# A change to a kernel

A Trainium2 kernel in Tile for eight cores. Each change is traced through the code before it is run; then its result is given, and at the end why.

## The inputs

From the reference program:

~~~python
D_MODEL = 1024
BATCH = 1
SEQ = 1024
DEPTH = 1
CHUNK = 64
D_MIX = D_MODEL
D_CONV = D_MIX // 2
CONV_GROUPS = 8
CONV_WIDTH = 31
HEAD_DIM = 64
N_HEADS = (D_MIX - D_CONV) // HEAD_DIM
N_KV = 2
GROUP = N_HEADS // N_KV
WINDOW = 128
WINDOW_CHUNKS = WINDOW // CHUNK
IN_COLS = 2 * D_CONV + N_HEADS * HEAD_DIM + 2 * N_KV * HEAD_DIM
N_EXPERTS = 32
TOP_K = 4
D_FF = D_MODEL
SWIGLU_LIMIT = 7.0
SWIGLU_ALPHA = 1.702
EXPERT_BLOCK = 128
EPS = 1e-5
kernel_name = "hybrid_conformer_swa_sink_moe_block"
_drawn_inputs = setup_float32
def setup_float32(seed: int = 0) -> dict:
    key = jax.random.key(0)
    ks = jax.random.split(key, 20)
    f32 = jnp.float32
    nrm = lambda k, shape, s: jax.random.normal(k, shape, f32) * s
    return {
        "x": nrm(ks[0], (BATCH, SEQ, D_MODEL), 1.0),
        "norm1_g": 1.0 + nrm(ks[1], (D_MODEL,), 0.02),
        "w_in": nrm(ks[2], (D_MODEL, IN_COLS), D_MODEL ** -0.5),
        "conv_w": nrm(ks[3], (CONV_WIDTH, D_CONV), CONV_WIDTH ** -0.5),
        "conv_b": nrm(ks[4], (D_CONV,), 0.02),
        "conv_ln_g": 1.0 + nrm(ks[5], (D_CONV,), 0.02),
        "conv_ln_b": nrm(ks[6], (D_CONV,), 0.02),
        "q_norm_g": 1.0 + nrm(ks[7], (HEAD_DIM,), 0.02),
        "k_norm_g": 1.0 + nrm(ks[8], (HEAD_DIM,), 0.02),
        "sinks": nrm(ks[9], (N_HEADS,), 1.0),
        "w_out": nrm(ks[10], (D_MIX, D_MODEL), D_MIX ** -0.5),
        "norm2_g": 1.0 + nrm(ks[11], (D_MODEL,), 0.02),
        "router_w": nrm(ks[12], (D_MODEL, N_EXPERTS), D_MODEL ** -0.5),
        "router_b": nrm(ks[13], (N_EXPERTS,), 0.01),
        "w1": nrm(ks[14], (N_EXPERTS, D_MODEL, 2 * D_FF), D_MODEL ** -0.5),
        "b1": nrm(ks[15], (N_EXPERTS, 2 * D_FF), 0.02),
        "w2": nrm(ks[16], (N_EXPERTS, D_FF, D_MODEL), D_FF ** -0.5),
        "b2": nrm(ks[17], (N_EXPERTS, D_MODEL), 0.02),
    }
def setup_float32(seed=0):
    import zlib
    import numpy as np
    out = dict(_drawn_inputs(seed))
    spreads = {}
    factors = {'q_norm_g': 6.055, 'k_norm_g': 3.577, 'sinks': 4.121, 'b1': 5.498, 'b2': 6.289}
    for name, (base, spread) in spreads.items():
        noise = np.random.default_rng([zlib.crc32(name.encode()), seed]).standard_normal(out[name].shape)
        drawn = base * np.exp(spread * noise) if base else spread * noise
        out[name] = __import__('jax').numpy.asarray(drawn.astype(out[name].dtype))
    for name, factor in factors.items():
        out[name] = (out[name] * factor).astype(out[name].dtype)
    return out
def setup_inputs():
    return {k: jnp.asarray(v).astype(jnp.bfloat16) for k, v in setup_float32(0).items()}
~~~

## The kernel

This version passes the check below. Parts that the changes do not touch are left out, as marked.

~~~python
import numpy as np
import ml_dtypes
import concourse.bass as bass
from concourse import mybir
from concourse.libnrt import PhysicalAddress, get_dma_mask_from_physical
from concourse.replica_groups import logical_to_physical_core_id
BF = mybir.dt.bfloat16
F32 = mybir.dt.float32
U32 = mybir.dt.uint32
I32 = mybir.dt.int32
ET = mybir.EngineType
AF = mybir.ActivationFunctionType
OP = mybir.AluOpType
AX = mybir.AxisListType
GROUPS = [list(range(8))]
EPS = 1e-5
W = 32
NE = 4
def input_shard_spec():
    return {}
def kernel(tc, ins, outs):
    nc = tc.nc
    out = outs[0]
    PS = bass.MemoryType.PSUM
    V, S, P, T, G = nc.vector, nc.scalar, nc.sync, nc.tensor, nc.gpsimd
# ... lines 26 to 41 left out
    with ExitStack() as es:
        big = es.enter_context(tc.tile_pool(name="big", bufs=1))
        wk = es.enter_context(tc.tile_pool(name="wk", bufs=1))
        pa = es.enter_context(tc.tile_pool(name="pa", bufs=5, space=PS))
        pcp = es.enter_context(tc.tile_pool(name="pcp", bufs=1, space=PS))
        pt = es.enter_context(tc.tile_pool(name="pt", bufs=2, space=PS))
        def bank():
            return pa.tile([128, 512], F32, name="bank")
        def tbank():
            return pt.tile([128, 1024], BF, name="tbank")
        es.enter_context(tc.manual_schedule(engines={ET.PE, ET.Activation, ET.DVE, ET.SP}))
        front = es.enter_context(ExitStack())
        front.enter_context(tc.manual_schedule(engines={ET.Pool}))
# ... lines 55 to 57 left out
        F = 2 * K48
        D = 3 * K48
        M = 3 * K48 + 32768
        r0 = [R0]
        def early(shape, dtype, name):
            n = int(np.prod(shape[1:])) * (4 if dtype in (F32, U32, I32) else 2)
            t = big.tile(shape, dtype, name=name, offset=r0[0])
            r0[0] += (n + 31) // 32 * 32
            assert r0[0] <= R0 + 8192
            return t
        xb = big.tile([128, 1024], BF, name="xb", offset=M)
        xa = big.tile([128, 1024], BF, name="xa", offset=F + 30720)
        w_qkv = [big.tile([128, 2, 768], BF, name=f"w_qkv{i}", offset=F + 3072 * i) for i in range(4)]
        w_cv = [big.tile([128, 4, 1024], BF, name=f"w_cv{i}", offset=F + 12288 + 8192 * i) for i in range(2)]
        w_o = [big.tile([128, 4, 1024], BF, name=f"w_o{i}", offset=F + 32768 + 8192 * i) for i in range(2)]
        win = ins["w_in"].rearrange("(k p) f -> p k f", p=128)
        wout = ins["w_out"].rearrange("(k p) f -> p k f", p=128)
        cb = wk.tile([128, 512], BF, name="cb")
        ident, tri, iota, ones = cb[:, 0:128], cb[:, 128:256], cb[:, 256:288], cb[:, 384:512]
# ... lines 77 to 79 left out
        S.dma_start(out=cb[:], in_=c_bf[:])
        S.dma_start(out=w_qkv[0][:], in_=win[:, 0:2, 1024:1792])
        S.dma_start(out=rowsA[0:8, :], in_=ins["norm1_g"][:].rearrange("(r c) -> r c", c=128))
        S.dma_start(out=rowsB[:], in_=ins["conv_w"][:, :].flatten().rearrange("(r c) -> r c", c=128))
        P.dma_start(out=xb[:], in_=ins["x"][0, bass.ds(pid * 128, 128), :])
        hoff = (pid * 128 + 960) % 1024
        P.dma_start(out=xa[0:64, :], in_=ins["x"][0, bass.ds(hoff, 64), :])
        P.dma_start(out=xa[64:128, :], in_=ins["x"][0, bass.ds(pid * 128, 64), :])
        flag = wk.tile([64, 1], F32, name="flag")
# ... lines 89 to 91 left out
        P.dma_start(out=flag[:], in_=c_fl[bass.ds(pid, 1), :, :].rearrange("o p f -> (o p) f"))
        P.dma_start(out=mrow[:], in_=c_mk[bass.ds(pid, 1), :])
        for i in range(2):
            P.dma_start(out=w_cv[i][:], in_=win[:, 4 * i:4 * i + 4, 0:1024])
        G.dma_start(out=rowsA[8:16, :], in_=ins["norm2_g"][:].rearrange("(r c) -> r c", c=128))
        G.dma_start(out=rowsA[16:80, :], in_=ins["b1"][bass.ds(pidg * 4, 4), :].rearrange("e (r c) -> (e r) c", c=128))
        G.dma_start(out=rowsA[80:81, 0:64], in_=ins["q_norm_g"][:].rearrange("(r c) -> r c", r=1))
        G.dma_start(out=rowsA[81:82, 0:64], in_=ins["k_norm_g"][:].rearrange("(r c) -> r c", r=1))
# ... lines 100 to 105 left out
        G.dma_start(out=cvb[:], in_=ins["conv_b"][:].rearrange("(r c) -> r c", r=1))
        lngb = big.tile([128, 2, 512], BF, name="lngb", offset=M + 14336)
        G.dma_start(out=lngb[:, 0, :], in_=ins["conv_ln_g"][:].rearrange("(r c) -> r c", r=1).partition_broadcast(128))
        G.dma_start(out=lngb[:, 1, :], in_=ins["conv_ln_b"][:].rearrange("(r c) -> r c", r=1).partition_broadcast(128))
        rwt = early([128, 8, 32], BF, "rwt")
        G.dma_start(out=rwt[:], in_=ins["router_w"].rearrange("(k p) f -> p k f", p=128))
        rbt = early([128, 32], BF, "rbt")
        G.dma_start(out=rbt[:], in_=ins["router_b"][:].rearrange("(r c) -> r c", r=1).partition_broadcast(128))
        b2t = big.tile([32, 1024], BF, name="b2t", offset=M + 16384)
        G.dma_start(out=b2t[:], in_=ins["b2"][:, :])
# ... lines 116 to 118 left out
        for e in range(NE):
            base = (e % 3) * K48
            w1t.append([big.tile([128, 2048], BF, name=f"w1_{e}_{k}", offset=base + 4096 * k) for k in range(8)])
            w2t.append([big.tile([128, 2, 1024], BF, name=f"w2_{e}_{k}", offset=base + 32768 + 4096 * k) for k in range(4)])
        gate = [None]
        def gated(load):
            if gate[0] is not None:
                tc.add_manual_dep(load.ins, gate[0].ins.name,
                                  mybir.DependencyInfo(mybir.DependencyClass.Sync, mybir.DependencyReason.DATA),
                                  reason="the exchange goes before the later experts' weights")
        def load_w1(e, ks=range(8)):
            src1 = ins["w1"][bass.ds(pid * 4 + e, 1)].rearrange("o (k p) f -> p (o k) f", p=128)
            for k in ks:
                gated(P.dma_start(out=w1t[e][k][:], in_=src1[:, k, :]))
        def load_w2(e):
            src2 = ins["w2"][bass.ds(pid * 4 + e, 1)].rearrange("o (k p) f -> p (o k) f", p=128)
            for k in range(4):
                gated(P.dma_start(out=w2t[e][k][:], in_=src2[:, 2 * k:2 * k + 2, :]))
        load_w1(0)
        load_w2(0)
        load_w1(1, range(4))
        nhalf = wk.tile([128, 16], F32, name="nhalf")
        V.memset(nhalf[:], -0.5)
        onesf = big.tile([128, 128], F32, name="onesf", offset=D + 32256)
        V.memset(onesf[:], 1.0)
        identf = early([128, 128], F32, "identf")
        V.tensor_copy(identf[:], ident)
        oi = wk.tile([1, 9, 4], I32, name="oi")
        V.memset(oi[:], 0)
        xls, xgs, sgs = [], [], []
        for lst, nme in ((xls, "xl"), (xgs, "xg"), (sgs, "sg")):
            for i in range(3 if nme == "xl" else 2):
                t = wk.tile([128, 256], BF, name=f"{nme}{i}")
                V.memset(t[:], 0.0)
                lst.append(t)
        yc = wk.tile([128, 2, 4, 256], BF, name="yc")
        V.memset(yc[:], 0.0)
        vA = wk.tile([128, 82], F32, name="vA")
        vB = early([128, 124], BF, "vB")
        g1m = wk.tile([128, 8], F32, name="g1m")
        uh = big.tile([128, 8, 192], BF, name="uh", offset=R1)
        ul = big.tile([128, 8, 192], BF, name="ul", offset=R1 + 3072)
        uc = big.tile([128, 8, 160], BF, name="uc", offset=R1 + 6144)
        junk = big.tile([128, 1024], BF, name="junk", offset=F + 28672)
# ... lines 163 to 173 left out
        tg = pcp.tile([128, 512], F32, name="pc")
        T.matmul(tg[:, 0:8], lhsT=rowsA[0:8, :], rhs=ident[0:8, 0:8], start=True, stop=True)
        V.tensor_scalar(out=g1m[:], in0=tg[:, 0:8], scalar1=-1.0, scalar2=None, op0=OP.add)
# ... lines 177 to 181 left out
        S.activation(out=uh[:, :, 0:64], in_=t3, func=AF.Copy)
        g1b = g1m[:].unsqueeze(2)
        V.tensor_tensor(out=ul[:, 0:4, 64:192], in0=uh[:, 0:4, 64:192], in1=g1b[:, 0:4].to_broadcast([128, 4, 128]), op=OP.mult)
        V.tensor_tensor(out=ul[:, 4:8, 64:192], in0=uh[:, 4:8, 64:192], in1=g1b[:, 4:8].to_broadcast([128, 4, 128]), op=OP.mult)
        V.tensor_tensor(out=ul[:, :, 0:64], in0=uh[:, :, 0:64], in1=g1b.to_broadcast([128, 8, 64]), op=OP.mult)
        V.tensor_copy(vB[:], tb1[:, 512:636])
        V.tensor_tensor(out=uc[:], in0=uh[:, :, 32:192], in1=ul[:, :, 32:192], op=OP.add)
        e2 = wk.tile([128, 2], F32, name="e2")
        ms = wk.tile([128, 2], F32, name="ms")
        rab = wk.tile([128, 2], F32, name="rab")
        for i, src in ((1, xb), (0, xa)):
            S.activation(out=junk[:], in_=src[:], func=AF.Square, accum_out=ms[:, i:i + 1])
        V.tensor_scalar(out=ms[:], in0=ms[:], scalar1=1.0 / 1024, scalar2=EPS, op0=OP.mult, op1=OP.add)
        V.tensor_scalar(out=e2[:], in0=ms[:], scalar1=64 * EPS, scalar2=None, op0=OP.mult)
        G.tensor_tensor(out=rab[:], in0=ms[:], in1=nhalf[:, 0:2], op=OP.pow)
        ra, rb = rab[:, 0:1], rab[:, 1:2]
        diag = big.tile([128, 4, 31, 128], BF, name="diag", offset=D)
# ... lines 199 to 202 left out
        def taps(eng, ct, t0):
            tn = min(4, 31 - t0)
            if eng is S:
                for t in range(t0, t0 + tn):
                    S.activation(out=diag[:, ct, t, :], in_=ident, func=AF.Copy, scale=vBf[:, t * 4 + ct:t * 4 + ct + 1])
                return
            eng.tensor_tensor(out=diag[:, ct, t0:t0 + tn, :], in0=ident.unsqueeze(1).to_broadcast([128, tn, 128]),
                              in1=vB3[:, ct, t0:t0 + tn].unsqueeze(2).to_broadcast([128, tn, 128]), op=OP.mult)
        dgb = big.tile([128, 128], F32, name="dgb", offset=D + 31744)
# ... lines 212 to 218 left out
        V.tensor_scalar(out=dgb[:], in0=identf[:], scalar1=rb, scalar2=0.5, op0=OP.mult, op1=OP.mult)
        V.tensor_scalar(out=dga[:], in0=identf[0:64, 0:64], scalar1=ra[0:64, :], scalar2=0.5, op0=OP.mult, op1=OP.mult)
        V.tensor_scalar(out=dga[:], in0=dga[:], scalar1=flag[:], scalar2=None, op0=OP.mult)
# ... lines 222 to 227 left out
        for c in range(4):
            for grp in range(2):
                for i, u in enumerate((uh, ul)):
                    for kk in range(2):
                        k = 2 * c + kk
                        f = dict(start=(i == 0 and k == 0), stop=(i == 1 and k == 7))
                        if grp == 0:
                            T.matmul(pskB[:, 0:256], lhsT=u[:, k, 64:192], rhs=w_qkv[c][:, kk, 512:768], **f)
                            T.matmul(pskA[:, 0:256], lhsT=u[:, k, 0:128], rhs=w_qkv[c][:, kk, 512:768], **f)
                        else:
                            T.matmul(psq[:, 0:512], lhsT=u[:, k, 64:192], rhs=w_qkv[c][:, kk, 0:512], **f)
        tbv = tbank()
        T.transpose(tbv[:, 0:82], rowsA[:], ident[0:82, 0:82])
        V.tensor_copy(vA[:], tbv[:, 0:82])
        g2T = vA[:, 8:16]
        gqk = wk.tile([64, 1], F32, name="gqk")
        V.tensor_scalar(out=gqk[:], in0=vA[0:64, 80:81], scalar1=vA[0:64, 81:82], scalar2=8.0, op0=OP.mult, op1=OP.mult)
        sinkf = early([128, 4], F32, "sinkf")
        V.tensor_copy(sinkf[:], sinkr[:])
        b1l = wk.tile([128, 64], F32, name="b1l")
        V.tensor_scalar(out=b1l[:], in0=vA[:, 16:80], scalar1=1.0, scalar2=None, op0=OP.add)
        pb = pcp.tile([128, 512], F32, name="pc")
        T.matmul(pb[:, 32:160], lhsT=onesf[:], rhs=dgb[:], start=True, stop=True)
        T.matmul(pb[:, 0:32], lhsT=onesf[0:64, :], rhs=dga[:, 32:64], start=True, stop=True)
        rbh = early([128, 160], F32, "rbh")
        S.activation(out=rbh[:], in_=pb[:, 0:160], func=AF.Copy)
        ssq = wk.tile([128, 12], F32, name="ssq")
        sq = big.tile([128, 512], F32, name="sq", offset=M + 12288)
        sq2 = big.tile([128, 256], F32, name="sq2", offset=R1 + 15104)
        rq = wk.tile([128, 12], F32, name="rq")
        qn = big.tile([128, 8, 64], F32, name="qn", offset=R1 + 9984)
        kn = big.tile([128, 2, 2, 64], F32, name="kn", offset=R1 + 12032)
        S.activation(out=sq2[:, 0:128], in_=pskA[:, 0:128], func=AF.Square)
        S.activation(out=sq2[:, 128:256], in_=pskB[:, 0:128], func=AF.Square)
        V.tensor_reduce(out=ssq[:, 8:12], in_=sq2[:].rearrange("p (h d) -> p h d", d=64), axis=AX.X, op=OP.add)
        k3 = ssq[:, 8:12].rearrange("p (i g) -> p i g", i=2)
        V.tensor_tensor(out=k3, in0=k3, in1=e2[:].unsqueeze(2).to_broadcast([128, 2, 2]), op=OP.add)
        G.tensor_tensor(out=rq[:, 8:12], in0=ssq[:, 8:12], in1=nhalf[:, 0:4], op=OP.pow)
        S.activation(out=sq[:], in_=psq[:, 0:512], func=AF.Square)
        V.tensor_reduce(out=ssq[:, 0:8], in_=sq[:].rearrange("p (h d) -> p h d", d=64), axis=AX.X, op=OP.add)
        V.tensor_scalar(out=ssq[:, 0:8], in0=ssq[:, 0:8], scalar1=e2[:, 1:2], scalar2=None, op0=OP.add)
        G.tensor_tensor(out=rq[:, 0:8], in0=ssq[:, 0:8], in1=nhalf[:, 0:8], op=OP.pow)
        for p in onG[9:]:
            taps(G, *p)
        vv = []
        for i, (ps, r) in enumerate(((pskA, ra), (pskB, rb))):
            t = early([128, 2, 2, 64], BF, f"v{i}")
            S.activation(out=t[:], in_=ps[:, 128:256].rearrange("p (g d) -> p g d", g=2).unsqueeze(2).to_broadcast([128, 2, 2, 64]),
                         func=AF.Copy, scale=r)
            vv.append(t)
        for i, ps in enumerate((pskA, pskB)):
            V.tensor_tensor(out=kn[:, i], in0=ps[:, 0:128].rearrange("p (h d) -> p h d", d=64),
                            in1=rq[:, 8 + 2 * i:10 + 2 * i].unsqueeze(2).to_broadcast([128, 2, 64]), op=OP.mult)
        z = big.tile([128, 4, 160], BF, name="z", offset=R1 + 8704)
        kT = big.tile([64, 2, 2, 128], F32, name="kT", offset=R1 + 4096)
        qT = big.tile([64, 2, 8, 64], F32, name="qT", offset=R1)
        rb2 = rbh[:].unsqueeze(1).to_broadcast([128, 2, 160])
        gss = [big.tile([128, 2, 160], F32, name=f"gs{cp}", offset=F + 9216 + 1280 * cp) for cp in range(2)]
        def conv_in(cp):
            pv, pg = bank(), bank()
            for part, ps in ((1, pg), (0, pv)):
                for c2 in range(2):
                    col = part * 512 + (cp * 2 + c2) * 128
                    for k in range(8):
                        T.matmul(ps[:, c2 * 160:(c2 + 1) * 160], lhsT=w_cv[k // 4][:, k % 4, col:col + 128], rhs=uc[:, k, :],
                                 start=(k == 0), stop=(k == 7))
            return pv, pg
        def gate_a(cp, pg):
            V.tensor_tensor(out=gss[cp][:], in0=pg[:, 0:320].rearrange("p (c t) -> p c t", c=2), in1=rb2, op=OP.mult)
            S.activation(out=gss[cp][:], in_=gss[cp][:], func=AF.Tanh)
        def gate_b(cp, pv):
            V.scalar_tensor_tensor(out=gss[cp][:], in0=gss[cp][:], scalar=1.0, in1=rb2, op0=OP.add, op1=OP.mult)
            V.tensor_tensor(out=z[:, cp * 2:cp * 2 + 2, :], in0=gss[cp][:], in1=pv[:, 0:320].rearrange("p (c t) -> p c t", c=2), op=OP.mult)
        pv0, pg0 = conv_in(0)
        gate_a(0, pg0)
        V.tensor_tensor(out=qn[:], in0=psq[:, 0:512].rearrange("p (h d) -> p h d", d=64),
                        in1=rq[:, 0:8].unsqueeze(2).to_broadcast([128, 8, 64]), op=OP.mult)
# ... lines 305 to 309 left out
        S.activation(out=kT[:].rearrange("p a g c -> p (a g c)"), in_=tk[0:64, 0:512], func=AF.Copy, scale=gqk[:])
        for hh in range(2):
# ... lines 312 to 322 left out
        mx = wk.tile([128, 2, 4], F32, name="mx")
        nmx = wk.tile([128, 2, 4], F32, name="nmx")
        den = wk.tile([128, 2, 4], F32, name="den")
        esk = wk.tile([128, 2, 4], F32, name="esk")
        ex = big.tile([128, 2, 4, 128], BF, name="ex", offset=R1 + 13056)
        pn = big.tile([128, 2, 4, 128], BF, name="pn", offset=R1 + 6144)
        pT = big.tile([128, 2, 4, 128], BF, name="pT", offset=R1 + 9984)
        mixT = big.tile([128, 8, 128], BF, name="mixT", offset=M + 2048)
# ... lines 331 to 348 left out
        V.tensor_tensor(out=rwf[:], in0=rwt[:], in1=g2T.unsqueeze(2).to_broadcast([128, 8, 32]), op=OP.mult)
# ... lines 350 to 353 left out
        st = wk.tile([128, 4, 6], F32, name="st")
        mv = wk.tile([128, 2], F32, name="mv")
        rl = wk.tile([128, 1], F32, name="rl")
        pc = pcp.tile([128, 512], F32, name="pc")
        def conv(ct):
            acc = pc[:, ct * 128:(ct + 1) * 128] if ct < 3 else pc3[:, 0:128]
            T.matmul(acc, lhsT=ones[0:1, :], rhs=cvb[:, ct * 128:(ct + 1) * 128], start=True, stop=False)
            for tap in range(31):
                T.matmul(acc, lhsT=z[:, ct, 2 + tap:130 + tap], rhs=diag[:, ct, tap, :],
                         start=False, stop=(tap == 30))
# ... lines 364 to 374 left out
        V.bn_stats(out=st[:, 3, :], in_=pc3[:, 0:128])
        V.bn_aggr(out=mv[:], in_=st[:])
        V.tensor_scalar(out=rl[:], in0=mv[:, 1:2], scalar1=EPS, scalar2=None, op0=OP.add)
        G.tensor_tensor(out=rl[:], in0=rl[:], in1=nhalf[:, 0:1], op=OP.pow)
# ... lines 379 to 393 left out
        y1 = big.tile([128, 512], F32, name="y1", offset=F)
        th = big.tile([128, 512], F32, name="th", offset=F + 2048)
        zs = big.tile([128, 512], BF, name="zs", offset=F + 4096)
        hv = [(slice(0, 384), pc[:, 0:384]), (slice(384, 512), pc3[:, 0:128])]
        for v_, src in hv:
            V.scalar_tensor_tensor(out=y1[:, v_], in0=src, scalar=mv[:, 0:1], in1=lngb[:, 0, v_], op0=OP.subtract, op1=OP.mult)
        hv = [slice(0, 256), slice(256, 512)]
        for v_ in hv:
            V.scalar_tensor_tensor(out=y1[:, v_], in0=y1[:, v_], scalar=rl[:], in1=lngb[:, 1, v_], op0=OP.mult, op1=OP.add)
            S.activation(out=th[:, v_], in_=y1[:, v_], func=AF.Tanh, scale=0.5)
        for i, v_ in enumerate(hv):
            V.scalar_tensor_tensor(out=zs[:, v_], in0=th[:, v_], scalar=1.0, in1=y1[:, v_], op0=OP.add, op1=OP.mult)
            tbz = tbank()
            for c2 in range(2):
                ct = 2 * i + c2
                T.transpose(tbz[:, c2 * 128:(c2 + 1) * 128], zs[:, ct * 128:(ct + 1) * 128], ident)
            S.activation(out=mixT[:, 2 * i:2 * i + 2, :].rearrange("p a b -> p (a b)"), in_=tbz[:, 0:256], func=AF.Copy, scale=0.5)
        for k in range(4):
            for n in range(2):
                T.matmul(ph[n][:], lhsT=mixT[:, k, :], rhs=w_o[0][:, k, n * 512:(n + 1) * 512], start=False, stop=(k == 3))
        h = big.tile([128, 1024], F32, name="h", offset=M + 4096)
        hT = big.tile([128, 8, 128], F32, name="hT", offset=F + 5120)
        vn = big.tile([128, 1024], BF, name="vn", offset=M + 8192)
        vcols = [slice(0, 512), slice(512, 768), slice(768, 1024)]
        vall = [big.tile([128, 8, v_.stop - v_.start], BF, name=f"vall{v_.start}", offset=D + 16 * v_.start) for v_ in vcols]
        msg = wk.tile([128, 32], BF, name="msg")
        msga = wk.tile([128, 8, 32], BF, name="msga")
        front.close()
        gb = es.enter_context(ExitStack())
        cc = gb.enter_context(tc.collective(replica_groups=GROUPS, shared_outs=[t[:] for t in vall] + [msga[:]], sems=4))
        def to_all(i, dst, src):
            inc = cc.remote_dma_broadcast_einops(dst, src, remote_sem=cc.sems[i], repeat="R p f -> S p R f")
            cc.wait_inc(cc.sems[i], inc, acquire=[dst])
        ss2 = wk.tile([128, 2], F32, name="ss2")
        r2 = wk.tile([128, 1], F32, name="r2")
        for n in range(2):
            V.tensor_copy(h[:, n * 512:(n + 1) * 512], ph[n][:])
            m = 1 - n
            S.activation(out=junk[:, m * 512:(m + 1) * 512], in_=ph[m][:], func=AF.Square, accum_out=ss2[:, m:m + 1])
        V.tensor_tensor(out=r2[:], in0=ss2[:, 0:1], in1=ss2[:, 1:2], op=OP.add)
        V.tensor_scalar(out=r2[:], in0=r2[:], scalar1=1.0 / 1024, scalar2=EPS, op0=OP.mult, op1=OP.add)
        G.tensor_tensor(out=r2[:], in0=r2[:], in1=nhalf[:, 0:1], op=OP.pow)
        for n in range(2):
            ps = bank()
            for k in range(4):
                T.transpose(ps[:, k * 128:(k + 1) * 128], h[:, (n * 4 + k) * 128:(n * 4 + k + 1) * 128], identf[:])
            dst = hT[:, n * 4:(n + 1) * 4, :].rearrange("p a b -> p (a b)")
            if n == 0:
                V.tensor_copy(dst, ps[:])
                V.tensor_scalar(out=vn[:, 0:512], in0=h[:, 0:512], scalar1=r2[:], scalar2=None, op0=OP.mult)
            else:
                S.activation(out=dst, in_=ps[:], func=AF.Copy)
                S.activation(out=vn[:, 512:1024], in_=h[:, 512:1024], func=AF.Copy, scale=r2[:])
        for i in range(2):
            to_all(i, vall[i][:], vn[:, vcols[i]])
        pl = bank()
        for k in range(8):
            T.matmul(pl[:, 0:32], lhsT=hT[:, k, :], rhs=rwf[:, k, :], start=(k == 0), stop=(k == 7))
        lg = early([128, 32], F32, "lg")
        V.scalar_tensor_tensor(out=lg[:], in0=pl[:, 0:32], scalar=r2[:], in1=rbt[:], op0=OP.mult, op1=OP.add)
        m8 = early([128, 8], F32, "m8")
        V.max(out=m8[:], in_=lg[:])
        i8 = early([128, 8], U32, "i8")
        V.max_index(out=i8[:], in_max=m8[:], in_values=lg[:])
        i8f = early([128, 8], F32, "i8f")
        V.tensor_copy(i8f[:], i8[:])
        oh = early([128, 32, 4], F32, "oh")
        V.tensor_tensor(out=oh[:], in0=iota.unsqueeze(2).to_broadcast([128, 32, 4]),
                        in1=i8f[:, 0:4].unsqueeze(1).to_broadcast([128, 32, 4]), op=OP.is_equal)
        mskb = early([128, 32], BF, "mskb")
        with nc.allow_low_precision("0 or 1"):
            V.tensor_reduce(out=mskb[:], in_=oh[:], axis=AX.X, op=OP.add)
        pr = bank()
        T.matmul(pr[:, 0:32], lhsT=tri, rhs=mskb[:], start=True, stop=True)
        rk = early([128, 32], F32, "rk")
        V.tensor_scalar(out=rk[:], in0=mskb[:], scalar1=-1000.0, scalar2=1000.0, op0=OP.mult, op1=OP.add)
        gate[0] = V.tensor_tensor(out=msg[:], in0=rk[:], in1=pr[:, 0:32], op=OP.add)
        to_all(3, msga[:], msg[:])
        to_all(2, vall[2][:], vn[:, vcols[2]])
        gb.close()
        ge = early([128, 32], F32, "ge")
        nm = wk.tile([128, 1], F32, name="nm")
        V.tensor_scalar(out=nm[:], in0=m8[:, 0:1], scalar1=-1.0, scalar2=None, op0=OP.mult)
        S.activation(out=ge[:], in_=lg[:], func=AF.Exp, bias=nm[:])
        gm = early([128, 32], F32, "gm")
        gs = wk.tile([128, 1], F32, name="gsum")
        V.scalar_tensor_tensor(out=gm[:], in0=ge[:], scalar=1.0, in1=mskb[:], op0=OP.mult, op1=OP.mult, accum_out=gs[:])
        V.reciprocal(out=gs[:], in_=gs[:])
        gt = wk.tile([128, 32], BF, name="gt")
        V.tensor_scalar(out=gt[:], in0=gm[:], scalar1=gs[:], scalar2=None, op0=OP.mult)
        XC = 3 * K48 + 16384
        spot = [XC]
        def late(shape, dtype, name):
            n = int(np.prod(shape[1:])) * (4 if dtype in (F32, U32, I32) else 2)
            t = big.tile(shape, dtype, name=name, offset=spot[0])
            spot[0] += (n + 31) // 32 * 32
            assert spot[0] <= XC + 16384
            return t
        key = late([1, 32], F32, "key")
        pcnt = bank()
        T.matmul(pcnt[0:1, 0:32], lhsT=ones[:, 0:1], rhs=mskb[:], start=True, stop=True)
        V.scalar_tensor_tensor(out=key[:], in0=pcnt[0:1, 0:32], scalar=float(W), in1=cb[0:1, 257:289], op0=OP.is_gt, op1=OP.mult)
        top = late([1, 16], F32, "top")
        ov = late([1, 18], I32, "ov")
        V.max(out=top[:, 0:8], in_=key[:])
        V.tensor_copy(ov[:, 0:1], top[:, 0:1])
        worst = nc.values_load(ov[0:1, 0:1], min_val=0, max_val=32, skip_runtime_bounds_check_because="1 + an expert's index, or 0")
        WX = 128 - W
        with tc.If(worst > 0):
# ... lines 503 to 510 left out
            with tc.For_i(0, times, 1) as it:
# ... lines 512 to 514 left out
                wa = [big.tile([128, 2048], BF, name=f"wa{k}", offset=F + 4096 * k) for k in range(8)]
                wb = [big.tile([128, 2, 1024], BF, name=f"wb{k}", offset=F + 32768 + 4096 * k) for k in range(4)]
                b1r = late([16, 128], BF, "b1r")
                P.dma_start(out=b1r[:], in_=ins["b1"][bass.ds(ex_, 1), :].rearrange("o (r c) -> (o r) c", c=128))
                srca = ins["w1"][bass.ds(ex_, 1)].rearrange("o (k p) f -> p (o k) f", p=128)
                srcb = ins["w2"][bass.ds(ex_, 1)].rearrange("o (k p) f -> p (o k) f", p=128)
                for k in range(8):
                    P.dma_start(out=wa[k][:], in_=srca[:, k, :])
                for k in range(4):
                    P.dma_start(out=wb[k][:], in_=srcb[:, 2 * k:2 * k + 2, :])
                tb = tbank()
                T.transpose(tb[:, 0:16], b1r[:], ident[0:16, 0:16])
                b1x = late([128, 16], F32, "b1x")
                V.tensor_copy(b1x[:], tb[:, 0:16])
                V.tensor_scalar(out=b1x[:, 8:16], in0=b1x[:, 8:16], scalar1=1.0, scalar2=None, op0=OP.add)
                pk = late([128, WX], BF, "pk")
                V.tensor_tensor(out=pk[:], in0=cb[:, 256 + W:384], in1=msg[:, bass.ds(ex_, 1)].to_broadcast([128, WX]), op=OP.is_equal)
                pkg = late([128, WX], BF, "pkg")
                V.tensor_tensor(out=pkg[:], in0=pk[:], in1=gt[:, bass.ds(ex_, 1)].to_broadcast([128, WX]), op=OP.mult)
                xx = late([128, 8, WX], BF, "xx")
                for hh in range(2):
                    ps = bank()
                    for k in range(4):
                        T.matmul(ps[:, k * WX:(k + 1) * WX], lhsT=vn[:, (hh * 4 + k) * 128:(hh * 4 + k + 1) * 128], rhs=pk[:], start=True, stop=True)
                    V.tensor_tensor(out=xx[:, hh * 4:hh * 4 + 4, :], in0=ps[:, 0:4 * WX].rearrange("p (k w) -> p k w", k=4),
                                    in1=g2T[:, hh * 4:hh * 4 + 4].unsqueeze(2).to_broadcast([128, 4, WX]), op=OP.mult)
                ax = late([128, 8, WX], BF, "ax")
                xgx, xlx, sgx = (late([128, WX], BF, n_) for n_ in ("xgx", "xlx", "sgx"))
                for j in range(8):
                    ps = bank()
                    for part in range(2):
                        for k in range(8):
                            T.matmul(ps[:, part * 256:part * 256 + WX], lhsT=wa[k][:, part * 1024 + j * 128:part * 1024 + (j + 1) * 128],
                                     rhs=xx[:, k, :], start=(k == 0), stop=(k == 7))
                    V.tensor_scalar(out=xgx[:], in0=ps[:, 0:WX], scalar1=b1x[:, j:j + 1], scalar2=7.0, op0=OP.add, op1=OP.min)
                    S.activation(out=sgx[:], in_=xgx[:], func=AF.Sigmoid, scale=1.702)
                    V.tensor_scalar(out=xlx[:], in0=ps[:, 256:256 + WX], scalar1=b1x[:, 8 + j:9 + j], scalar2=8.0, op0=OP.add, op1=OP.min)
                    V.scalar_tensor_tensor(out=xlx[:], in0=xlx[:], scalar=-6.0, in1=xgx[:], op0=OP.max, op1=OP.mult)
                    V.tensor_tensor(out=ax[:, j, :], in0=sgx[:], in1=xlx[:], op=OP.mult)
                tb = tbank()
                T.transpose(tb[0:WX, 0:128], pkg[:], ident)
                ct_ = late([WX, 128], BF, "ct_")
                S.activation(out=ct_[:], in_=tb[0:WX, 0:128], func=AF.Copy)
                yx = late([WX, 1024], BF, "yx")
                for n in range(2):
                    ps = bank()
                    for j in range(8):
                        T.matmul(ps[0:WX, :], lhsT=ax[:, j, :], rhs=wb[j // 2][:, j % 2, n * 512:(n + 1) * 512], start=(j == 0), stop=(j == 7))
                    S.activation(out=yx[:, n * 512:(n + 1) * 512], in_=ps[0:WX, :], func=AF.Copy)
                    ps = bank()
                    T.matmul(ps[:], lhsT=ct_[:], rhs=yx[:, n * 512:(n + 1) * 512], start=True, stop=True)
                    V.tensor_tensor(out=h[:, n * 512:(n + 1) * 512], in0=ps[:], in1=h[:, n * 512:(n + 1) * 512], op=OP.add)
        load_w1(1, range(4, 8))
        load_w2(1)
        load_w1(2)
        load_w2(2)
        sel = big.tile([128, 32, W], BF, name="sel", offset=M + 10240)
        V.tensor_tensor(out=sel[:], in0=iota.unsqueeze(1).to_broadcast([128, 32, W]),
                        in1=msg[:].unsqueeze(2).to_broadcast([128, 32, W]), op=OP.is_equal)
        cT = big.tile([128, 8, 8, 16], BF, name="cT", offset=M + 2048)
        sel4 = sel[:].rearrange("p (R e) (h r) -> p h e R r", e=4, h=2)
        gth3 = gt[:].rearrange("p (R e) -> p e R", e=4)
        for hh in range(2):
            V.tensor_tensor(out=cT[:, hh * 4:(hh + 1) * 4, :, :], in0=sel4[:, hh],
                            in1=gth3.unsqueeze(3).to_broadcast([128, 4, 8, 16]), op=OP.mult)
        cmb = big.tile([128, 8, 128], BF, name="cmb", offset=M)
        tb = tbank()
        for f in range(8):
            T.transpose(tb[:, f * 128:(f + 1) * 128], cT[:, f, :, :].rearrange("p a b -> p (a b)"), ident)
        S.activation(out=cmb[:].rearrange("p a b -> p (a b)"), in_=tb[:], func=AF.Copy)
        gT = wk.tile([32, 128], BF, name="gT")
        tb = tbank()
        T.transpose(tb[0:32, 0:128], gt[:], ident)
        S.activation(out=gT[:], in_=tb[0:32, 0:128], func=AF.Copy)
        xc = [big.tile([128, 8, 256], BF, name=f"xc{e}", offset=XC + 4096 * e) for e in range(NE)]
        actc = big.tile([128, 8, 256], BF, name="actc", offset=M + 8192)
        ys = big.tile([128, 2, 4, 2, 8, 16], BF, name="ys", offset=M + 12288)
        for e in range(NE):
            V.memset(xc[e][:, :, 0:16], 0.0)
        mlt = wk.tile([128, 8, 4], BF, name="mlt")
        pick = wk.tile([128, NE, 8, W], BF, name="pick")
        def own(n, e=0):
            return msga[:, :, bass.ds(pidv * 4 + e, n)]
        def offsets():
            V.tensor_scalar(out=mlt[:], in0=own(4), scalar1=float(W), scalar2=None, op0=OP.is_lt)
            po = bank()
            for s in range(8):
                T.matmul(po[0:1, 4 * s:32].rearrange("p (a b) -> p a b", b=4), lhsT=ones[:, 0:1],
                         rhs=mlt[:, s, :].unsqueeze(1).to_broadcast([128, 8 - s, 4]), start=(s == 0), stop=(s == 7))
            V.tensor_copy(oi[:, 1:8, :].rearrange("p a b -> p (a b)"), po[0:1, 0:28])
            V.tensor_scalar(out=oi[:, 8, :], in0=po[0:1, 28:32], scalar1=16.0, scalar2=None, op0=OP.max)
        def pick_one(e):
            V.tensor_tensor(out=pick[:, e], in0=iota.unsqueeze(1).to_broadcast([128, 8, W]),
                            in1=own(1, e).to_broadcast([128, 8, W]), op=OP.is_equal)
        bounds = dict(min_val=0, max_val=256 - W, skip_runtime_bounds_check_because="sums of at most 7 counts clamped to 32")
        nb = dict(min_val=16, max_val=256, skip_runtime_bounds_check_because="sum of 8 counts clamped to 32")
        PEt, At, Vt = ET.PE, ET.Activation, ET.DVE
        offs, sr = {}, {}
        ysends = []
        def dyn(ap, et, e):
            return ap.shape_from_register(sr[et, e])
        def load_offs(e):
            _, offs[e] = nc.values_load_multi_w_load_instructions(oi[0:1, 0:8, e], engines=[Vt], **bounds)
        def vtok(s, k):
            i = 0 if k < 4 else k // 2 - 1
            c = k * 128 - vcols[i].start
            return vall[i][:, s, c:c + 128]
        def gather_mm(e, s0):
            ps = bank()
            for i in range(2):
                for k in range(8):
                    T.matmul(ps[:, i * 256 + k * 32:i * 256 + (k + 1) * 32], lhsT=vtok(s0 + i, k),
                             rhs=pick[:, e, s0 + i, :], start=True, stop=True)
            return ps
        def gather_out(e, s0, ps):
            for i in range(2):
                V.tensor_tensor(out=xc[e][:, :, bass.ds(offs[e][s0 + i], W)], in0=ps[:, i * 256:(i + 1) * 256].rearrange("p (k w) -> p k w", k=8),
                                in1=g2T.unsqueeze(2).to_broadcast([128, 8, W]), op=OP.mult)
        def spread(e, half, srcs):
            for s in srcs:
                V.tensor_copy(ys[:, half, :, :, s, :],
                              yc[:, half, :, bass.ds(offs[e][s], W)].rearrange("p k (h r) -> p k h r", h=2))
        def w1_mm(e, j):
            ps = bank()
            for part in range(2):
                col = part * 1024 + j * 128
                for k in range(8):
                    T.matmul(dyn(ps[:, part * 256:(part + 1) * 256], PEt, e), lhsT=w1t[e][k][:, col:col + 128],
                             rhs=dyn(xc[e][:, k, :], PEt, e), start=(k == 0), stop=(k == 7))
            return ps
        def act_a(e, j, ps):
            bc = 16 + e * 16 + j
            V.tensor_scalar(out=dyn(xgs[j % 2][:], Vt, e), in0=dyn(ps[:, 0:256], Vt, e), scalar1=vA[:, bc:bc + 1], scalar2=7.0, op0=OP.add, op1=OP.min)
            S.activation(out=dyn(xls[j % 3][:], At, e), in_=dyn(ps[:, 256:512], At, e), func=AF.Identity, bias=b1l[:, e * 16 + 8 + j:e * 16 + 9 + j])
        def act_b(e, j):
            xl, xg, sg = xls[j % 3], xgs[j % 2], sgs[j % 2]
            S.activation(out=sg[:], in_=xg[:], func=AF.Sigmoid, scale=1.702)
            V.tensor_scalar(out=xl[:], in0=xl[:], scalar1=8.0, scalar2=-6.0, op0=OP.min, op1=OP.max)
            V.tensor_tensor(out=xl[:], in0=xl[:], in1=xg[:], op=OP.mult)
        def act_c(e, j):
            V.tensor_tensor(out=actc[:, j, :], in0=sgs[j % 2][:], in1=xls[j % 3][:], op=OP.mult)
        def give_back(e, cols=slice(0, 1024), sem=None):
            sem = cc.sems[e if sem is None else sem]
            inc = cc.remote_dma_broadcast_einops(yr[e][:, :, cols], ysends[e][:, :, cols], remote_sem=sem,
                                                 rearrange="R (S r) f c -> S (R r) f c")
            cc.wait_inc(sem, inc, acquire=[yr[e][:, :, cols]])
        if True:
            offsets()
            pick_one(0)
            load_offs(0)
            for eng, et in ((V, Vt), (T, PEt), (S, At)):
                _, nv = nc.values_load_multi_w_load_instructions(oi[0:1, 8, :], engines=[et], **nb)
                for e in range(NE):
                    eng.move_shape([eng.shape_register(e)], [[(1, nv[e])]])
# ... lines 669 to 674 left out
            def w2_piece(e, p):
                ps = bank()
                for i in range(2):
                    d = 2 * p + i
# ... lines 679 to 684 left out
                if et == Vt:
                    V.tensor_copy(dst, src)
                else:
                    S.activation(out=dst, in_=src, func=AF.Copy)
            def rows(e, half):
                if half == 0:
                    ysends.append(big.tile([128, 2, 1024], BF, name=f"ysend{e}", offset=XC + 4096 * e))
                tb = tbank()
                for hh in range(2):
                    for k in range(4):
                        T.transpose(tb[:, hh * 512 + k * 128:hh * 512 + (k + 1) * 128],
                                    ys[:, half, k, hh].rearrange("p s r -> p (s r)"), ident)
                S.activation(out=ysends[e][:, :, half * 512:(half + 1) * 512], in_=tb[:].rearrange("p (h c) -> p h c", h=2), func=AF.Copy)
            yr = []
            for e in range(NE):
                for j in range(8):
                    ps = w1_mm(e, j)
                    act_a(e, j, ps)
                    if j > 0:
                        act_b(e, j - 1)
                    if j > 1:
                        act_c(e, j - 2)
                    if j < 2 and e > 0:
                        spread(e - 1, 1, range(4 * j, 4 * j + 4))
                    if j == 1 and e + 1 < NE:
                        pick_one(e + 1)
                    if j == 2 and e + 1 < NE:
                        load_offs(e + 1)
                act_b(e, 7)
                act_c(e, 6)
                act_c(e, 7)
                if e > 0:
                    rows(e - 1, 0)
                    rows(e - 1, 1)
                gps = [gather_mm(e + 1, 2 * i) for i in range(4)] if e + 1 < NE else []
                for p in range(4):
                    if gps:
                        gather_out(e + 1, 2 * p, gps[p])
# ... lines 723 to 728 left out
                if e == 1:
                    every = [big.tile([128, 8, 512], BF, name=f"every{n}", offset=K48 + 16384 + 8192 * n) for n in range(2)]
                    yr = [big.tile([128, 2, 1024], BF, name=f"yr{i}", offset=K48 + 4096 * i) for i in range(NE)]
                if e == 2:
                    rb = es.enter_context(ExitStack())
                    cc = rb.enter_context(tc.collective(replica_groups=GROUPS, shared_outs=[t[:] for t in yr + every], sems=7))
                    give_back(0)
                    give_back(1)
                if e == 3:
                    give_back(2)
            spread(3, 1, range(8))
            for half in range(2):
                rows(3, half)
                give_back(3, slice(half * 512, (half + 1) * 512), 3 + half)
        outv = out[0].rearrange("(r p) f -> p r f", p=128)
        pf = [bank(), bank()]
        obs = []
        for n in range(2):
            T.matmul(pf[n][:], lhsT=gT[:], rhs=b2t[:, n * 512:(n + 1) * 512], start=True, stop=False)
            for e in range(3):
                for hh in range(2):
                    T.matmul(pf[n][:], lhsT=cmb[:, hh * 4 + e, :], rhs=yr[e][:, hh, n * 512:(n + 1) * 512], start=False, stop=False)
        for n in range(2):
            for hh in range(2):
                T.matmul(pf[n][:], lhsT=cmb[:, hh * 4 + 3, :], rhs=yr[3][:, hh, n * 512:(n + 1) * 512], start=False, stop=(hh == 1))
            ob = big.tile([128, 512], BF, name=f"ob{n}", offset=3 * K48 + 1024 * n)
            V.tensor_tensor(out=ob[:], in0=pf[n][:], in1=h[:, n * 512:(n + 1) * 512], op=OP.add)
            obs.append(ob)
            for arm in tc.SwitchCoreId([ET.Pool], n=128):
                rank = arm.logical % 8
                first = arm.logical - rank
                if rank:
                    pa_ = logical_to_physical_core_id(first, 0)
                    to = PhysicalAddress.from_phys(pa_, node_id=arm.node_id_4)
                    cc.remote_dma(every[n][:, rank, :], ob[:], remote_sem=cc.sems[5 + n], pid=to.pnc, routing_id=to.rid,
                                  dma_engine_mask=get_dma_mask_from_physical(arm.pa.phys, to.phys))
                else:
                    total = sum(get_dma_mask_from_physical(logical_to_physical_core_id(first + r, 0), arm.pa.phys).bit_count()
                                for r in range(1, 8))
                    cc.wait_inc(cc.sems[5 + n], total, acquire=[every[n][:]])
        rb.close()
        with tc.If(pid == 0):
# ... lines 771 to 774 left out
~~~

## The check

Each version is built for the chip and then run in the instruction-level simulator with its race detector on. The run must end, and the outputs must be finite and agree with the reference within bounds. A version can fail by a data race, a semaphore race, a deadlock, NaN or inf, wrong values, a read of memory that it has not written, or a refusal by the build. The simulator fills memory that was never written with NaN and refuses most reads of bytes that still belong to an earlier tile. Tile gives a tile its slot at its first write; tiles of one tag take their slots in the order in which the code first writes them, while other ready work may be reordered; a deadlock over slots is found when the kernel is built. The race detector takes semaphore waits and drains, with what follows from them, as order. Queue order serves between TensorE's matmuls and transposes, except in the row-tile case below; on another engine it does not order a compute instruction's write after an earlier compute instruction's read, whatever the distance. It also counts as data races, when nothing orders them, two engines on one PSUM bank and 32-partition quadrant, reads included; two matmuls from different row tiles of one tiling mode into one bank and quadrant; and two Pool instructions in which different Q7 cores both read or both write the same 16 partitions, the cores being counted from each operand's start partition. A wait on an engine's compute instruction covers its earlier compute instructions. Most reads of SBUF or PSUM bytes last written under another tensor's name are refused, padding included.

## Change 1, to the kernel above

~~~diff
--- before.py
+++ after.py
@@ -134,6 +134,8 @@
             src2 = ins["w2"][bass.ds(pid * 4 + e, 1)].rearrange("o (k p) f -> p (o k) f", p=128)
             for k in range(4):
                 gated(P.dma_start(out=w2t[e][k][:], in_=src2[:, 2 * k:2 * k + 2, :]))
+        g2b = big.tile([128, 1024], BF, name="g2b", offset=M + 12288)
+        P.dma_start(out=g2b[:], in_=ins["norm2_g"][:].rearrange("(r c) -> r c", r=1).partition_broadcast(128))
         load_w1(0)
         load_w2(0)
         load_w1(1, range(4))
@@ -252,7 +254,7 @@
         rbh = early([128, 160], F32, "rbh")
         S.activation(out=rbh[:], in_=pb[:, 0:160], func=AF.Copy)
         ssq = wk.tile([128, 12], F32, name="ssq")
-        sq = big.tile([128, 512], F32, name="sq", offset=M + 12288)
+        sq = big.tile([128, 512], F32, name="sq", offset=M + 10240)
         sq2 = big.tile([128, 256], F32, name="sq2", offset=R1 + 15104)
         rq = wk.tile([128, 12], F32, name="rq")
         qn = big.tile([128, 8, 64], F32, name="qn", offset=R1 + 9984)
@@ -418,12 +420,11 @@
         vall = [big.tile([128, 8, v_.stop - v_.start], BF, name=f"vall{v_.start}", offset=D + 16 * v_.start) for v_ in vcols]
         msg = wk.tile([128, 32], BF, name="msg")
         msga = wk.tile([128, 8, 32], BF, name="msga")
-        front.close()
         gb = es.enter_context(ExitStack())
         cc = gb.enter_context(tc.collective(replica_groups=GROUPS, shared_outs=[t[:] for t in vall] + [msga[:]], sems=4))
+        to_wait = []
         def to_all(i, dst, src):
-            inc = cc.remote_dma_broadcast_einops(dst, src, remote_sem=cc.sems[i], repeat="R p f -> S p R f")
-            cc.wait_inc(cc.sems[i], inc, acquire=[dst])
+            to_wait.append((cc.sems[i], cc.remote_dma_broadcast_einops(dst, src, remote_sem=cc.sems[i], repeat="R p f -> S p R f"), dst))
         ss2 = wk.tile([128, 2], F32, name="ss2")
         r2 = wk.tile([128, 1], F32, name="r2")
         for n in range(2):
@@ -440,10 +441,10 @@
             dst = hT[:, n * 4:(n + 1) * 4, :].rearrange("p a b -> p (a b)")
             if n == 0:
                 V.tensor_copy(dst, ps[:])
-                V.tensor_scalar(out=vn[:, 0:512], in0=h[:, 0:512], scalar1=r2[:], scalar2=None, op0=OP.mult)
             else:
                 S.activation(out=dst, in_=ps[:], func=AF.Copy)
-                S.activation(out=vn[:, 512:1024], in_=h[:, 512:1024], func=AF.Copy, scale=r2[:])
+            v_ = slice(n * 512, (n + 1) * 512)
+            V.scalar_tensor_tensor(out=vn[:, v_], in0=h[:, v_], scalar=r2[:], in1=g2b[:, v_], op0=OP.mult, op1=OP.mult)
         for i in range(2):
             to_all(i, vall[i][:], vn[:, vcols[i]])
         pl = bank()
@@ -470,6 +471,8 @@
         gate[0] = V.tensor_tensor(out=msg[:], in0=rk[:], in1=pr[:, 0:32], op=OP.add)
         to_all(3, msga[:], msg[:])
         to_all(2, vall[2][:], vn[:, vcols[2]])
+        for sem, inc, dst in to_wait:
+            cc.wait_inc(sem, inc, acquire=[dst])
         gb.close()
         ge = early([128, 32], F32, "ge")
         nm = wk.tile([128, 1], F32, name="nm")
@@ -536,8 +539,7 @@
                     ps = bank()
                     for k in range(4):
                         T.matmul(ps[:, k * WX:(k + 1) * WX], lhsT=vn[:, (hh * 4 + k) * 128:(hh * 4 + k + 1) * 128], rhs=pk[:], start=True, stop=True)
-                    V.tensor_tensor(out=xx[:, hh * 4:hh * 4 + 4, :], in0=ps[:, 0:4 * WX].rearrange("p (k w) -> p k w", k=4),
-                                    in1=g2T[:, hh * 4:hh * 4 + 4].unsqueeze(2).to_broadcast([128, 4, WX]), op=OP.mult)
+                    V.tensor_copy(xx[:, hh * 4:hh * 4 + 4, :], ps[:, 0:4 * WX].rearrange("p (k w) -> p k w", k=4))
                 ax = late([128, 8, WX], BF, "ax")
                 xgx, xlx, sgx = (late([128, WX], BF, n_) for n_ in ("xgx", "xlx", "sgx"))
                 for j in range(8):
@@ -564,6 +566,7 @@
                     ps = bank()
                     T.matmul(ps[:], lhsT=ct_[:], rhs=yx[:, n * 512:(n + 1) * 512], start=True, stop=True)
                     V.tensor_tensor(out=h[:, n * 512:(n + 1) * 512], in0=ps[:], in1=h[:, n * 512:(n + 1) * 512], op=OP.add)
+        front.close()
         load_w1(1, range(4, 8))
         load_w2(1)
         load_w1(2)
@@ -575,17 +578,8 @@
         sel4 = sel[:].rearrange("p (R e) (h r) -> p h e R r", e=4, h=2)
         gth3 = gt[:].rearrange("p (R e) -> p e R", e=4)
         for hh in range(2):
-            V.tensor_tensor(out=cT[:, hh * 4:(hh + 1) * 4, :, :], in0=sel4[:, hh],
+            G.tensor_tensor(out=cT[:, hh * 4:(hh + 1) * 4, :, :], in0=sel4[:, hh],
                             in1=gth3.unsqueeze(3).to_broadcast([128, 4, 8, 16]), op=OP.mult)
-        cmb = big.tile([128, 8, 128], BF, name="cmb", offset=M)
-        tb = tbank()
-        for f in range(8):
-            T.transpose(tb[:, f * 128:(f + 1) * 128], cT[:, f, :, :].rearrange("p a b -> p (a b)"), ident)
-        S.activation(out=cmb[:].rearrange("p a b -> p (a b)"), in_=tb[:], func=AF.Copy)
-        gT = wk.tile([32, 128], BF, name="gT")
-        tb = tbank()
-        T.transpose(tb[0:32, 0:128], gt[:], ident)
-        S.activation(out=gT[:], in_=tb[0:32, 0:128], func=AF.Copy)
         xc = [big.tile([128, 8, 256], BF, name=f"xc{e}", offset=XC + 4096 * e) for e in range(NE)]
         actc = big.tile([128, 8, 256], BF, name="actc", offset=M + 8192)
         ys = big.tile([128, 2, 4, 2, 8, 16], BF, name="ys", offset=M + 12288)
@@ -614,7 +608,7 @@
         def dyn(ap, et, e):
             return ap.shape_from_register(sr[et, e])
         def load_offs(e):
-            _, offs[e] = nc.values_load_multi_w_load_instructions(oi[0:1, 0:8, e], engines=[Vt], **bounds)
+            _, offs[e] = nc.values_load_multi_w_load_instructions(oi[0:1, 0:8, e], engines=[Vt, At], **bounds)
         def vtok(s, k):
             i = 0 if k < 4 else k // 2 - 1
             c = k * 128 - vcols[i].start
@@ -628,8 +622,11 @@
             return ps
         def gather_out(e, s0, ps):
             for i in range(2):
-                V.tensor_tensor(out=xc[e][:, :, bass.ds(offs[e][s0 + i], W)], in0=ps[:, i * 256:(i + 1) * 256].rearrange("p (k w) -> p k w", k=8),
-                                in1=g2T.unsqueeze(2).to_broadcast([128, 8, W]), op=OP.mult)
+                dst, src = xc[e][:, :, bass.ds(offs[e][s0 + i], W)], ps[:, i * 256:(i + 1) * 256].rearrange("p (k w) -> p k w", k=8)
+                if s0 % 4 == 0:
+                    V.tensor_copy(dst, src)
+                else:
+                    S.activation(out=dst, in_=src, func=AF.Copy)
         def spread(e, half, srcs):
             for s in srcs:
                 V.tensor_copy(ys[:, half, :, :, s, :],
@@ -650,6 +647,8 @@
             xl, xg, sg = xls[j % 3], xgs[j % 2], sgs[j % 2]
             S.activation(out=sg[:], in_=xg[:], func=AF.Sigmoid, scale=1.702)
             V.tensor_scalar(out=xl[:], in0=xl[:], scalar1=8.0, scalar2=-6.0, op0=OP.min, op1=OP.max)
+        def act_m(e, j):
+            xl, xg = xls[j % 3], xgs[j % 2]
             V.tensor_tensor(out=xl[:], in0=xl[:], in1=xg[:], op=OP.mult)
         def act_c(e, j):
             V.tensor_tensor(out=actc[:, j, :], in0=sgs[j % 2][:], in1=xls[j % 3][:], op=OP.mult)
@@ -657,7 +656,10 @@
             sem = cc.sems[e if sem is None else sem]
             inc = cc.remote_dma_broadcast_einops(yr[e][:, :, cols], ysends[e][:, :, cols], remote_sem=sem,
                                                  rearrange="R (S r) f c -> S (R r) f c")
-            cc.wait_inc(sem, inc, acquire=[yr[e][:, :, cols]])
+            return lambda: cc.wait_inc(sem, inc, acquire=[yr[e][:, :, cols]])
+        wmb = bank()
+        for i in range(10):
+            T.matmul(wmb[:], lhsT=ident, rhs=cb[:], start=True, stop=True)
         if True:
             offsets()
             pick_one(0)
@@ -704,6 +706,8 @@
                         act_b(e, j - 1)
                     if j > 1:
                         act_c(e, j - 2)
+                    if j > 0:
+                        act_m(e, j - 1)
                     if j < 2 and e > 0:
                         spread(e - 1, 1, range(4 * j, 4 * j + 4))
                     if j == 1 and e + 1 < NE:
@@ -712,7 +716,18 @@
                         load_offs(e + 1)
                 act_b(e, 7)
                 act_c(e, 6)
+                act_m(e, 7)
                 act_c(e, 7)
+                if e == 0:
+                    cmb = big.tile([128, 8, 128], BF, name="cmb", offset=M)
+                    tb = tbank()
+                    for f in range(8):
+                        T.transpose(tb[:, f * 128:(f + 1) * 128], cT[:, f, :, :].rearrange("p a b -> p (a b)"), ident)
+                    S.activation(out=cmb[:].rearrange("p a b -> p (a b)"), in_=tb[:], func=AF.Copy)
+                    gT = wk.tile([32, 128], BF, name="gT")
+                    tb = tbank()
+                    T.transpose(tb[0:32, 0:128], gt[:], ident)
+                    S.activation(out=gT[:], in_=tb[0:32, 0:128], func=AF.Copy)
                 if e > 0:
                     rows(e - 1, 0)
                     rows(e - 1, 1)
@@ -732,14 +747,15 @@
                 if e == 2:
                     rb = es.enter_context(ExitStack())
                     cc = rb.enter_context(tc.collective(replica_groups=GROUPS, shared_outs=[t[:] for t in yr + every], sems=7))
-                    give_back(0)
-                    give_back(1)
+                    back = [give_back(0), give_back(1)]
                 if e == 3:
-                    give_back(2)
+                    back.append(give_back(2))
             spread(3, 1, range(8))
             for half in range(2):
                 rows(3, half)
-                give_back(3, slice(half * 512, (half + 1) * 512), 3 + half)
+                back.append(give_back(3, slice(half * 512, (half + 1) * 512), 3 + half))
+            for wait in back:
+                wait()
         outv = out[0].rearrange("(r p) f -> p r f", p=128)
         pf = [bank(), bank()]
         obs = []
~~~

### Trace

1. Hunks in order.
- `g2b`, 2048 bytes at M+12288, loaded on SP.
- `sq` moves to M+10240.
- `front.close()` moves below the overflow `If`, so Pool keeps code order longer.
- `to_all` only sends; its waits are collected in `to_wait`.
- `vn` takes norm2's gain, both halves on DVE.
- The four waits come before `gb.close()`.
- `xx` becomes a plain copy.
- `cT` moves to Pool; `cmb` and `gT` move into expert 0, using two `tbank` tiles.
- `load_offs` also loads on ACT.
- `gather_out` alternates DVE and ACT without the gain.
- `act_b` is split into `act_b` and `act_m`.
- `give_back` returns its wait.
- `wmb` is a new `bank` tile with ten matmuls.

2. Space of `g2b`. 1024 bf16 take 2048 bytes, M+12288 to M+14336, where `lngb` begins. `sq` is 512 fp32, 2048 bytes, M+10240 to M+12288, ending where `g2b` starts. `vn` ends at M+10240. `sel` takes M+10240 to M+12288 later, after `sq` was read by its reduce. `ys` takes M+12288 to M+16384 and is first written by a spread, after the `vn` writes that read `g2b`. Printed tiles do not collide. Could an unseen tile sit in either range for too long? Lines 77 to 79, 100 to 105, 116 to 118 and 305 to 348 are partly or wholly left out. A long-lived tile at M+10240 would make ACT wait at `sq`; that is a residual risk of deadlock and no printed line shows it.

3. Source of `g2b`. `norm2_g` is bf16 and so is the tile, so HWDGE needs no cast, which the Trainium skill's DMA page would forbid off Pool. The source repeats a row with a zero step; that page allows a source to repeat. All 128 partitions and 1024 columns are written.

4. Arithmetic of the gain. Earlier, `vn` = h·r2, and `gather_out` and `xx` multiplied by `g2T`. Now `V.scalar_tensor_tensor(... in0=h, scalar=r2, in1=g2b, mult, mult)` gives h·r2·g2, and both consumers copy. Column f of `g2b` is `norm2_g[f]`; `g2T[p, k]` is `norm2_g[k*128+p]`; `vtok(s,k)` takes columns k·128 on. The same factor falls on each element, once. The router uses `hT` and `rwf`, not `vn`, so it gets no second gain. One rounding goes away. Inputs are SBUF, start partition 0, so the operands are legal. The values agree.

5. Can a remote send leave before `vn` is ready? `to_all(0)` sends columns 0:512, `to_all(1)` 512:768, `to_all(2)` 768:1024; all follow both writes in code, and each depends on the write that covers its columns.

6. Pool in code order during the first exchange. Its queue is: collective entry, pow for `r2`, sends 0, 1, 3, 2, then waits 0, 1, 3, 2, then the close. Could a wait hold back something that satisfies it? Every core issues all four sends before its first wait, and sends 3 and 2 need only `msg` and `vn`, which DVE produces without a wait on the exchange. The entry needs `diag`'s space free, and the convolution stands earlier on PE. `pow` for `r2` comes after the entry, and peers reach the entry by the same path. Then Pool reaches the `If`, whose condition needs only `key`. No cycle appears. Each semaphore index 0 to 3 has one send and one wait, so the deferred waits cannot be met by another's increments.

7. Context nesting: `front` opens, `gb` opens, `gb.close()`, the `If` closes, then `front.close()`. The order is properly nested.

8. `cT` on Pool. Operands are SBUF bf16 `sel`, `gt` and `cT`; none is PSUM. The views have partition plus three dims. Both instructions start at partition 0 on all 128, so each Q7 core keeps its own sixteen. They write different halves of `cT`. Does `actc` (M+8192 to M+12288) overwrite `sel` while Pool still reads? `actc` is a new tile over `sel`'s bytes, so `act_c(0, 0)` at j = 2 on DVE waits for Pool's release. Pool needs only `sel` and `gt`, both earlier on DVE; no cycle.

9. `cmb` later. `cT` at M+2048 to M+4096 is covered by no printed later tile before its transposes. `cmb` at M to M+2048 lies above `xc[3]`, which ends at XC+16384 = M. The readers are the final matmuls. The two `tbank` tiles are each written and then read by ACT before `rows` takes the slots again at e = 1. `gT` is written before its final use.

10. `wmb`. Lhs `ident`, rhs `cb[:]`, 512 fp32 columns, one bank; `cb` was loaded whole by one DMA. The result is never read. The ten writes are all on PE, same tile position, so queue order serves. The slot is first written before `po` in code order and is released after the tenth; the next owner's first write waits for that. It closes.

11. `gather_out` across engines. Slices overlap: with counts 10, 12, 9 the starts are 0, 10, 22, each 32 wide, and zeros in a tail must be overwritten by the next source. Now s = 0, 1 on DVE, 2, 3 on ACT, 4, 5 on DVE, 6, 7 on ACT. Does s = 2 possibly land before s = 1? Both write the same tile `xc[e]` at register offsets; the range is not known at build, so Tile's write-after-write edge covers it with a semaphore, and code order 0, 2, 4, 6 is kept. The last reaches at most 224+32 = 256. Each `ps` bank is read by one engine only, so DVE and ACT do not meet there.

12. Would the added edges lock? At e + 1 four gather banks are held, leaving one of five. The printed loop drains `gps[p]` before piece p; ACT's p = 1 waits for DVE's p = 0, DVE's p = 2 for ACT's p = 1. All precede the piece that would need their slot. `w2_piece` is partly left out, but its call order after `gather_out` within the loop is unseen in lines 723 to 728; the bank demand is as before.

13. `offs` on ACT. `engines=[Vt, At]` gives registers on both; `load_offs(0)` follows `offsets()`, later ones come at j = 2, ahead of `gather_out(e + 1)`. `oi` row 0 is the memset zero. ACT holds fewer live values than DVE, whose spreads also need older offsets.

14. Split activation. At j = 1: `act_a(1)`, `act_b(0)`, `act_m(0)`. At j = 2: `act_a(2)` writes xl2, xg0; `act_m(0)` already read xg0. Then `act_b(1)`, `act_c(0)` reads sg0 and xl0, `act_m(1)`. At j = 7 `act_m(6)`; tail `act_b(7)`, `act_c(6)`, `act_m(7)`, `act_c(7)`. Every product comes after clamp and before its use; no buffer is retaken early.

15. Deferred give-back waits. The lambda binds `sem`, `inc`, `e`, `cols` per call; `yr` and `cc` are not rebound after e = 2. Semaphores 0, 1, 2, 3, 4 each get one send and one wait; 5 and 6 serve `every`. The waits run before the final matmuls' code and `acquire` the `yr` slices, covering both halves of `yr[3]`. If Pool is reordered, a wait for e = 0 ahead of a later send needs only sends already issued everywhere. `rb.close()` stays behind all.

16. Weighing. No printed fault. The riskiest new access is ACT's overlapping register-offset write to `xc[e]`, closed by the shared tile and code order of `gather_out`. What remains is unseen placement around M+10240 and M+12288, and the collective under an ordered Pool. The forecast is a pass.

Verdict before the run: it passes the check (chance of passing: 76 in 100).

### Result

The version passed the check.

## Why change 1 passed

A near version deadlocked:

~~~text
concourse.bass_interp.DeadlockException: Deadlock detected!
Tile bank_506 (needed by I-507, InstMatmult from kernel.py::294) is waiting for a slot of tag 'bank' (without tag= or offset=, a tile's tag is its name) of pool 'pa' (bufs=5); all of that tag's slots are held by bank_366, bank_367, bank_368, bank_466, bank_467.
Tile sq_432 (needed by I-442, InstActivation from kernel.py::268) is waiting for a slot of tag 'offset=192512 bytes=2048 bufs=1 align_bytes=32' of pool 'big' (bufs=1); all of that tag's slots are held by g2b_217.
If the tiles on a line above must be live at the same time, raise bufs= for their tag or give some of them another tag.
[cut]
~~~

From that version to this one:

~~~diff
--- before.py
+++ after.py
@@ -255,5 +255,5 @@
         S.activation(out=rbh[:], in_=pb[:, 0:160], func=AF.Copy)
         ssq = wk.tile([128, 12], F32, name="ssq")
-        sq = big.tile([128, 512], F32, name="sq", offset=M + 12288)
+        sq = big.tile([128, 512], F32, name="sq", offset=M + 10240)
         sq2 = big.tile([128, 256], F32, name="sq2", offset=R1 + 15104)
         rq = wk.tile([128, 12], F32, name="rq")
~~~

The place that could most easily break is the space of `g2b`, loaded early at `offset=M + 12288` and last read by the `vn` writes, `in1=g2b[:, v_]`, late in the front. The line that keeps it right is `sq = big.tile([128, 512], F32, name="sq", offset=M + 10240)`. `sq` is 512 fp32, 2048 bytes, and ends at M+12288, where `g2b` begins.

In the near version `sq` stayed at `M + 12288`. The message names it: `sq_432` waits for a slot held by `g2b_217`. `g2b` is released only after the `vn` writes. These run on DVE, but they read `h`, which depends on the attention, whose queries are scaled from `S.activation(out=sq[:], in_=psq[:, 0:512], func=AF.Square)`. So the square waits for its own descendants. The `bank` line of the message is likely a consequence: with ACT held, the banks in front are not released.

The rule, that a tile takes its slot at its first write and a held slot makes it wait, comes from the message and Tile. In the kernel before change 1, no `g2b` existed there. The change's other moves, such as the deferred waits, hold as well: `cc.wait_inc` by default only declares a count and holds no engine.

On a chip. No chip run of this version is shown, and a pass in the simulator leaves that open.

The trace in hindsight. The forecast was right. Step 2 decided it: it recounted `g2b` and `sq` as adjacent and named ACT waiting at `sq` as the deadlock risk, though it did not say that the old offset would have collided. Its doubt about unseen tiles near M+10240 is settled by the run; it rested on left-out lines.

Step 6 is false in "Its queue is: collective entry, pow for `r2`, sends 0, 1, 3, 2, then waits 0, 1, 3, 2": a default `wait_inc` executes nothing on Pool. No cycle follows either way.

Step 15 is false likewise in "The waits run before the final matmuls' code": nothing runs there, and the final matmuls wait for the counts because they read the `yr` slices named in `acquire=`. Step 12's order of the pieces rests on left-out lines.

To carry over. When a change adds a long-lived tile at a fixed offset, list every tile at overlapping bytes first written, in program order, between the new tile's first write and its last read, and check whether that read depends on them; if so, the build finds a deadlock.
